# A change to a kernel

A Trainium2 kernel in Tile. Each change is traced through the code before it is run; then its result is given, and at the end why.

## The inputs

From the reference program:

~~~python
D_MODEL = 2048
BATCH = 1
SEQ = 512
DEPTH = 1
GRID_W = 64
CTX_LEN = 256
HG_WIDTH = 1024
HY_WIDTH = D_MODEL - HG_WIDTH
HG_HEAD_DIM = 128
HG_HEADS = HG_WIDTH // HG_HEAD_DIM
HG_ROW_HEADS = HG_HEADS // 2
CHUNK = 64
SHORT_CONV = 3
N_BANDS = 16
FILTER_EMB = 1 + 2 * N_BANDS
FILTER_HIDDEN = 64
FILTER_TARGET = 1e-2
FAST_DECAY_PCT = 0.3
SLOW_DECAY_PCT = 1.5
FILTER_SHIFT = 0.05
D_FF = 4 * D_MODEL
N_MOD = 6
PROJ_WIDTH = 5 * HG_WIDTH + 3 * HY_WIDTH
EPS = 1e-6
kernel_name = "hgrn2_hyena_parallel_prefix_block"
_drawn_inputs = setup_inputs
def setup_inputs(seed: int = 0) -> dict:
    key = jax.random.key(seed)
    ks = jax.random.split(key, 24)
    nrm = lambda k, shape, scale: scale * jax.random.normal(k, shape, jnp.float32)
    return {
        "x": nrm(ks[0], (BATCH, SEQ, D_MODEL), 1.0),
        "c": nrm(ks[1], (BATCH, D_MODEL), 1.0),
        "ctx": nrm(ks[2], (BATCH, CTX_LEN, D_MODEL), 1.0),
        "c_ctx": nrm(ks[3], (D_MODEL,), 1.0),
        "w_ada": nrm(ks[4], (DEPTH, D_MODEL, N_MOD * D_MODEL), 0.5 * D_MODEL ** -0.5),
        "b_ada": nrm(ks[5], (DEPTH, N_MOD * D_MODEL), 0.02),
        "norm1_g": 1.0 + nrm(ks[6], (DEPTH, D_MODEL), 0.05),
        "w_in": nrm(ks[7], (DEPTH, D_MODEL, PROJ_WIDTH), D_MODEL ** -0.5),
        "hgrn_lb_logits": nrm(ks[8], (2, DEPTH + 1, HG_WIDTH), 0.5),
        "hgrn_norm_g": 1.0 + nrm(ks[9], (DEPTH, HG_WIDTH), 0.05),
        "hy_conv_w": nrm(ks[10], (DEPTH, SHORT_CONV, 3 * HY_WIDTH), SHORT_CONV ** -0.5),
        "hy_conv_b": nrm(ks[11], (DEPTH, 3 * HY_WIDTH), 0.02),
        "flt_w1": nrm(ks[12], (DEPTH, FILTER_EMB, FILTER_HIDDEN), FILTER_EMB ** -0.5),
        "flt_b1": nrm(ks[13], (DEPTH, FILTER_HIDDEN), 0.1),
        "flt_freq": 1.0 + nrm(ks[14], (DEPTH, FILTER_HIDDEN), 0.05),
        "flt_w2": nrm(ks[15], (DEPTH, FILTER_HIDDEN, FILTER_HIDDEN), FILTER_HIDDEN ** -0.5),
        "flt_b2": nrm(ks[16], (DEPTH, FILTER_HIDDEN), 0.1),
        "flt_w3": nrm(ks[17], (DEPTH, FILTER_HIDDEN, 2 * HY_WIDTH), FILTER_HIDDEN ** -0.5),
        "hy_bias": nrm(ks[18], (DEPTH, HY_WIDTH), 0.5),
        "w_out": nrm(ks[19], (DEPTH, D_MODEL, D_MODEL), D_MODEL ** -0.5),
        "norm2_g": 1.0 + nrm(ks[20], (DEPTH, D_MODEL), 0.05),
        "w_mlp1": nrm(ks[21], (DEPTH, D_MODEL, D_FF), D_MODEL ** -0.5),
        "w_mlp2": nrm(ks[22], (DEPTH, D_FF, D_MODEL), D_FF ** -0.5),
        "final_norm_g": 1.0 + nrm(ks[23], (D_MODEL,), 0.05),
    }
def setup_inputs(seed=0):
    import zlib
    import numpy as np
    out = dict(_drawn_inputs(seed))
    spreads = {}
    factors = {'ctx': 8.0,
     'c_ctx': 8.0,
     'hgrn_norm_g': 8.0,
     'hy_conv_b': 3.914,
     'flt_freq': 4.067,
     'norm2_g': 3.552}
    for name, (base, spread) in spreads.items():
        noise = np.random.default_rng([zlib.crc32(name.encode()), seed]).standard_normal(out[name].shape)
        drawn = base * np.exp(spread * noise) if base else spread * noise
        out[name] = __import__('jax').numpy.asarray(drawn.astype(out[name].dtype))
    for name, factor in factors.items():
        out[name] = (out[name] * factor).astype(out[name].dtype)
    return out
~~~

## The kernel

This version passes the check below. Parts that the changes do not touch are left out, as marked.

~~~python
import math
import numpy as np
import concourse.bacc as _bacc
import concourse.bass as bass
from concourse import mybir
from concourse.bass_utils import run_bass_kernel_spmd
from concourse.masks import make_identity
from concourse.tile import TileContext
F32 = mybir.dt.float32
F32R = mybir.dt.float32r
BF16 = mybir.dt.bfloat16
U32 = mybir.dt.uint32
AF = mybir.ActivationFunctionType
ALU = mybir.AluOpType
P = 128
L = 512
LC = 256
D = 2048
KB = D // P
W = 1024
H = 8
DFF = 8192
CH = 64
NCH = L // CH
EPS = 1e-6
RAW, WB = 3, 3
MISC_QUEUE = "scalar"
NPRE, PRE_CTX = 2, 0
DVE_ROWS = (1, 3, 5)
FILTER_AT = {0: (0, 1, 2, 3)}
def constants():
    f = np.float32
    pos = np.arange(L, dtype=f)[:, None]
    t = pos / f(L - 1)
    bands = np.linspace(1e-4, 15, 16, dtype=f)[None, :]
    ang = bands * f(2.0 * math.pi) * pos / f(L)
    z = np.concatenate([t, np.cos(ang), -np.sin(ang)], axis=-1).astype(f)
    order = np.concatenate([np.arange(0, L, 2), np.arange(1, L, 2)])
    z_t = np.ascontiguousarray(z[order].T)
    neg_t = np.ascontiguousarray(-t[order, 0].reshape(4, P).T)
    delta = np.abs(np.linspace(math.log(1e-2) / 1.5, math.log(1e-2) / 0.3, W)).astype(f)[None]
    j = np.arange(256)[:, None].astype(np.float64)
    m = np.arange(256)[None, :].astype(np.float64)
    ae = math.pi * (2 * m + 1) * (2 * j) / 1024
    ao = math.pi * (2 * m + 1) * (2 * j + 1) / 1024
    mats = np.stack([np.cos(ae), np.cos(ao), np.sin(ae), np.sin(ao), np.cos(ae).T, np.sin(ae).T])
    mats = np.ascontiguousarray(mats.reshape(6, 2, P, 256).transpose(2, 0, 1, 3)).astype(f)
    a = np.arange(CH)
    tri = np.zeros((P, 2, P), np.uint32)
    for i in range(2):
        sl = slice(i * CH, (i + 1) * CH)
        tri[sl, 0, sl] = a[:, None] <= a[None, :]
        tri[sl, 1, sl] = a[:, None] >= a[None, :]
    return {"k_zt": z_t, "k_negt": neg_t, "k_delta": delta, "k_mats": mats, "k_tri": tri}
class Stop(Exception):
    pass
def build(nc, tc, A, out, dbg=None, stop=None):
    stack = []
    try:
        body(nc, tc, A, out, stack, dbg or {}, stop)
    except Stop:
        pass
    while stack:
        stack.pop()[1].__exit__(None, None, None)
def body(nc, tc, A, out, stack, dbg, stop):
    act, vec, pe, dma = nc.scalar, nc.vector, nc.tensor, nc.sync.dma_start
    mdma = getattr(nc, MISC_QUEUE).dma_start
    right = "right"
    tt = lambda o, x, y, op: vec.tensor_tensor(out=o, in0=x, in1=y, op=op)
    def pool(name, bufs=1, **kw):
        p = tc.tile_pool(name=name, bufs=bufs, **kw)
        t = p.__enter__()
        stack.append((name, p))
        return t
    def close(name):
        i = next(i for i, (n, _) in enumerate(stack) if n == name)
        stack.pop(i)[1].__exit__(None, None, None)
    def dump(name, ap):
        if name in dbg:
            dma(dbg[name], ap)
    def check(name):
        if stop == name:
            raise Stop
    w_ada, w_in, w_out = A["w_ada"][0], A["w_in"][0], A["w_out"][0]
    w1, w2 = A["w_mlp1"][0], A["w_mlp2"][0]
    GP = pool("G")
    PS = pool("PS", space=bass.MemoryType.PSUM)
    DR = pool("DR", space=bass.MemoryType.DRAM)
    def bank(i):
        return PS.tile([P, 512], F32, tag=f"b{i}", name=f"bank{i}")
    mixs = [DR.tile([P, 512], F32, name=f"mixs{i}") for i in range(16)]
    kscr = [DR.tile([P, 4 * 512], F32, name=f"kscr{i}") for i in range(4)]
    qscr = [DR.tile([P, 512], F32, name=f"qscr{i}") for i in range(NPRE)]
    gscr = [DR.tile([P, 512], F32, name=f"gscr{i}") for i in range(NPRE)]
    grow = DR.tile([2, D], F32, name="grow")
    ident = GP.tile([P, P], F32, name="ident")
    make_identity(nc, ident)
    ones = GP.tile([P, P], F32, name="ones")
    vec.memset(ones, 1.0)
    eps = GP.tile([P, 1], F32, name="eps")
    vec.memset(eps, EPS)
    MP = pool("M", side=right)
    mat = MP.tile([P, 2, 4, 2, 256], F32R, name="mat")
    AP_ = pool("A")
    WP = pool("W")
    HP = pool("H", side=right)
    def wraw():
        return WP.tile([P, 1024], F32, tag="raw", bufs=RAW, name="raw")
    def wsplit(raw, n=1024):
        hi = WP.tile([P, 1024], F32R, tag="whi", bufs=WB, name="whi")
        lo = WP.tile([P, 1024], F32R, tag="wlo", bufs=WB, name="wlo")
        act.copy(hi[:, :n], raw[:, :n])
        tt(lo[:, :n], raw[:, :n], hi[:, :n].bitcast(F32), ALU.subtract)
        return hi, lo
    class Stream:
        def __init__(self, items, la=RAW, sa=WB - 1):
            self.items, self.la, self.sa, self.side = items, la, sa, None
            self.raw, self.sp, self.nl, self.ns, self.n = {}, {}, 0, 0, 0
        def advance(self):
            while self.nl < min(len(self.items), self.n + self.la + 1):
                t = wraw()
                ap = self.items[self.nl]
                dma(t.rearrange("p (k n) -> p k n", n=ap.shape[1]), ap.rearrange("(k p) n -> p k n", p=P))
                self.raw[self.nl] = t
                self.nl += 1
            while self.ns < min(self.nl, self.n + self.sa + 1):
                self.sp[self.ns] = wsplit(self.raw.pop(self.ns))
                self.ns += 1
        def get(self):
            self.advance()
            hi, lo = self.sp.pop(self.n)
            n = self.items[self.n].shape[1]
            self.n += 1
            if self.side:
                self.side()
            return (t.rearrange("p (k n) -> p k n", n=n) for t in (hi, lo))
    class Side:
        def __init__(self, tasks, total):
            self.tasks, self.rate, self.due = list(tasks), len(tasks) / total, 0.0
        def __call__(self):
            self.due += self.rate
            while self.due >= 1.0 and self.tasks:
                self.tasks.pop(0)()
                self.due -= 1.0
        def flush(self):
            while self.tasks:
                self.tasks.pop(0)()
    def mm3(ps, wh, wl, xh, xl, start, stop_):
        pe.matmul(ps, wh, xh, start=start, stop=False, skip_group_check=True)
        pe.matmul(ps, wh, xl, start=False, stop=False, skip_group_check=True)
        pe.matmul(ps, wl, xh, start=False, stop=stop_, skip_group_check=True)
    def rsqrt_small(v, scale, pl, tag, add=EPS):
        n = v.shape[1]
        m = pl.tile([P, n], F32, tag=tag + "rm", name=tag + "rm")
        q = pl.tile([P, n], F32, tag=tag + "rq", name=tag + "rq")
        vec.tensor_scalar(out=m, in0=v, scalar1=scale, scalar2=add, op0=ALU.mult, op1=ALU.add)
        act.activation(out=v, in_=m, func=AF.Sqrt)
        vec.reciprocal(v, v)
        tt(q, v, v, ALU.mult)
        tt(q, q, m, ALU.mult)
        vec.tensor_scalar(out=q, in0=q, scalar1=-0.5, scalar2=1.5, op0=ALU.mult, op1=ALU.add)
        tt(v, v, q, ALU.mult)
    def make_u(u, xp, t, scale, bias):
        act.activation(out=t, in_=xp, func=AF.Identity, scale=scale, bias=bias)
        act.copy(u[:, 0], t)
        tt(u[:, 1], t, u[:, 0].bitcast(F32), ALU.subtract)
    c16 = HP.tile([P, 2, 16], F32, name="c16")
    dma(c16[:, 0], A["c"][0].rearrange("(p k) -> p k", k=16))
    dma(c16[:, 1], A["c_ctx"].rearrange("(p k) -> p k", k=16))
    sil = GP.tile([P, 16, 2], F32, name="sil")
    sig = HP.tile([P, 2, 16], F32, name="sig")
    act.activation(out=sig, in_=c16, func=AF.Sigmoid)
    for i in range(2):
        tt(sil[:, :, i], sig[:, i], c16[:, i], ALU.mult)
    def ada_view(k0, nk, c0, n):
        return w_ada.rearrange("(p k) n -> p k n", k=16)[:, k0:k0 + nk, c0:c0 + n]
    ring = [("wa", HP, 2), ("raw", WP, RAW), ("whi", WP, WB), ("wlo", WP, WB)]
    slots = [(t, p, n) for t, p, n in ring for _ in range(n)]
    nslot = [0]
    def load_wa(p):
        r = []
        for i in range(8):
            t, pl, n = slots[nslot[0] % len(slots)]
            nslot[0] += 1
            wa = pl.tile([P, 2, 2, 256], F32, tag=t, bufs=n, name="wa")
            for j in range(2):
                dma(wa[:, :, j, :], ada_view(i * 2, 2, j * D + p * 256, 256))
            r.append(wa)
        return r
    was = {0: load_wa(0)}
    def rows_to_cols(name, parts):
        n = sum(p.shape[0] for p in parts)
        st = HP.tile([P, P], F32, tag="vst", bufs=2, name="vst")
        r = 0
        for ap in parts:
            dma(st[r:r + ap.shape[0], :], ap)
            r += ap.shape[0]
        ps = bank(7)
        pe.transpose(ps[:, 0:n], st[0:n, :], ident[0:n, 0:n])
        t = GP.tile([P, n], F32, name=name)
        vec.tensor_copy(out=t, in_=ps[:, 0:n])
        return t
    rw = lambda ap: ap.rearrange("(r p) -> r p", p=P)
    v1 = rows_to_cols("v1", [rw(A["b_ada"][0]), rw(A["norm1_g"][0]), rw(A["norm2_g"][0])])
    bada, g1n, g2n = v1[:, 0:96], v1[:, 96:112], v1[:, 112:128]
    xs = []
    ss = HP.tile([P, 4], F32, name="ss")
    for i in range(4):
        t = HP.tile([P, D], F32, tag=f"x{i}", name=f"x{i}")
        dma(t, A["x"][0][i * P:(i + 1) * P, :])
        xs.append(t)
    for i in range(4):
        jk = AP_.tile([P, D], BF16, tag=f"A{8 + i}", name="junk")
        act.activation(out=jk, in_=xs[i], func=AF.Square, accum_out=ss[:, i:i + 1])
    rsqrt_small(ss, 1.0 / D, HP, "x")
    for i in range(4):
        act.activation(out=xs[i], in_=xs[i], func=AF.Copy, scale=ss[:, i:i + 1])
    MAGIC = 1.5 * 2.0 ** 23
    C1 = 6.28125
    C2 = 2.0 * math.pi - 6.28125
    PI = float(np.float32(3.1415925))
    rnf = GP.tile([P, 8], F32, name="rnf")
    flt = {}
    def ga(shape=(P, 512)):
        return WP.tile(list(shape), F32, tag="ga", bufs=3, name="ga")
    def gacc(shape=(P, 512)):
        return WP.tile(list(shape), F32, tag="gacc", bufs=1, name="gacc")
    def load_mat(dst, j, i):
        m = ga()
        mdma(m, A["k_mats"][:, i].rearrange("p a b -> p (a b)"))
        h_, l_ = (dst[:, s, j].rearrange("p a b -> p (a b)") for s in range(2))
        act.copy(h_, m)
        tt(l_, m, h_.bitcast(F32), ALU.subtract)
    def filter_mlp():
        zt = ga((33, 512))
        mdma(zt, A["k_zt"])
        fw1 = HP.tile([33, 64], F32, name="fw1")
        mdma(fw1, A["flt_w1"][0])
        fw2 = HP.tile([64, 64], F32, name="fw2")
        mdma(fw2, A["flt_w2"][0])
        fv = HP.tile([64, 3], F32, name="fv")
        for i, n in enumerate(("flt_b1", "flt_b2", "flt_freq")):
            mdma(fv[:, i:i + 1], A[n][0].rearrange("(p o) -> p o", o=1))
        negt = HP.tile([P, 4], F32, name="negt")
        mdma(negt, A["k_negt"])
        def sine_layer(w, rhs, bias, h):
            ps = bank(5)
            pe.matmul(ps[0:64, :], w, rhs, start=True, stop=True)
            y, n = ga((64, 512)), ga((64, 512))
            vec.tensor_scalar(out=y, in0=ps[0:64, :], scalar1=bias, scalar2=fv[:, 2:3], op0=ALU.add, op1=ALU.mult)
            vec.tensor_scalar(out=n, in0=y, scalar1=1.0 / (2.0 * math.pi), scalar2=MAGIC, op0=ALU.mult, op1=ALU.add)
            vec.tensor_scalar(out=n, in0=n, scalar1=-MAGIC, scalar2=None, op0=ALU.add)
            vec.scalar_tensor_tensor(out=y, in0=n, scalar=-C1, in1=y, op0=ALU.mult, op1=ALU.add)
            vec.scalar_tensor_tensor(out=y, in0=n, scalar=-C2, in1=y, op0=ALU.mult, op1=ALU.add)
            vec.tensor_scalar(out=y, in0=y, scalar1=PI, scalar2=-PI, op0=ALU.min, op1=ALU.max)
            act.activation(out=h, in_=y, func=AF.Sin)
            return h
        h1 = sine_layer(fw1, zt, fv[:, 0:1], gacc((64, 512)))
        h2 = sine_layer(fw2, h1, fv[:, 1:2], HP.tile([64, 512], F32, name="h2"))
        w3 = []
        for j in range(2):
            t = AP_.tile([64, 2, 2, 256], F32, tag=f"A{14 + j}", name="w3")
            for s in range(2):
                mdma(t[:, :, s], A["flt_w3"][0][:, s * W + j * 512:s * W + j * 512 + 512].rearrange("p (g c) -> p g c", g=2))
            w3.append(t)
        dl = AP_.tile([P, W], F32, tag="A13", name="dl")
        mdma(dl, A["k_delta"].broadcast_to([P, W]))
        flt.update(h2=h2, negt=negt, w3=w3, dl=dl)
    def forward(banks, q, ut):
        ps = bank(banks[q])
        for m in range(2):
            for jt in range(2):
                ms = slice(m * P, (m + 1) * P)
                mm3(ps[:, m * 256:(m + 1) * 256], mat[:, 0, q, jt, ms], mat[:, 1, q, jt, ms],
                    ut[:, jt, 0], ut[:, jt, 1], m == 0 and jt == 0, jt == 1)
        return ps
    def filter_group(g):
        c0 = g * 256
        w3, dl = flt["w3"][g // 2][:, g % 2], flt["dl"][:, c0:c0 + 256]
        hbr = HP.tile([1, 2, 256], F32, tag="hbr", name="hbr")
        mdma(hbr[:, 0], A["hy_bias"][:, c0:c0 + 256])
        fs, sq = [], []
        for par in range(2):
            f = HP.tile([P, 2, 2, 256], F32, tag=f"ff{par}", name="ff")
            for jt in range(2):
                i = 2 * par + jt
                ps = bank(4 + i)
                pe.matmul(ps, flt["h2"][:, i * P:(i + 1) * P], w3.rearrange("p a b -> p (a b)"), start=True, stop=True)
                e = ga((P, 256))
                act.activation(out=e, in_=dl, func=AF.Exp, scale=flt["negt"][:, i:i + 1])
                vec.scalar_tensor_tensor(out=f[:, jt], in0=e.unsqueeze(1).broadcast_to([P, 2, 256]), scalar=0.05,
                                         in1=ps.rearrange("p (s c) -> p s c", s=2), op0=ALU.add, op1=ALU.mult)
            if par == 0:
                vec.memset(f[0:1, 0, 1, :], 0.0)
            s2 = HP.tile([P, 2, 512], F32, tag=f"fs{par}", name="fsq")
            act.activation(out=s2, in_=f.rearrange("p j s c -> p j (s c)"), func=AF.Square)
            fs.append(f)
            sq.append(s2)
        tt(sq[0], sq[0], sq[1], ALU.add)
        ps = bank(5)
        for jt in range(2):
            pe.matmul(ps[0:2, :], ones[:, 0:2], sq[0][:, jt], start=jt == 0, stop=jt == 1)
        sr = HP.tile([1, 256], F32, tag="sr", name="sr")
        act.copy(sr, ps[0:1, 256:512])
        tt(sr, ps[0:1, 0:256], sr, ALU.add)
        ps = bank(6)
        for b in range(2):
            pe.matmul(ps[:, 2 * b:2 * b + 2], sr[0:1, b * P:(b + 1) * P], ones[0:1, 0:2], start=True, stop=True)
        vec.tensor_copy(out=rnf[:, 2 * g:2 * g + 2], in_=ps[:, 0:4].rearrange("p (b t) -> p b t", t=2)[:, :, 0])
        act.activation(out=hbr[:, 1], in_=sr, func=AF.Sqrt)
        tt(hbr[:, 0], hbr[:, 0], hbr[:, 1], ALU.mult)
        tt(fs[0][0:1, 0, 0, :], fs[0][0:1, 0, 0, :], hbr[:, 0], ALU.add)
        kv = kscr[g].rearrange("p (a b) -> p a b", a=4)
        sc = 1.0 / 512
        for s, op in ((0, ALU.add), (1, ALU.subtract)):
            tl = []
            for par in range(2):
                d_ = HP.tile([P, 2, 2, 256], F32R, tag=f"fs{par}", name="fsd")
                t = gacc((P, 2, 256))
                tt(t, fs[par][:, :, 0], fs[par][:, :, 1], op)
                act.copy(d_[:, :, 0], t)
                tt(d_[:, :, 1], t, d_[:, :, 0].bitcast(F32), ALU.subtract)
                tl.append(d_)
            bs = ga()
            act.activation(out=bs, in_=forward((4, 5, 6, 7), 2 * s + 1, tl[1]), func=AF.Copy, scale=sc)
            a = forward((4, 5, 6, 7), 2 * s, tl[0])
            kt = HP.tile([P, 2, 512], F32, tag="fk", name="kt")
            vec.scalar_tensor_tensor(out=kt[:, 0], in0=a, scalar=sc, in1=bs, op0=ALU.mult, op1=ALU.add)
            vec.scalar_tensor_tensor(out=kt[:, 1], in0=a, scalar=sc if s == 0 else -sc, in1=bs, op0=ALU.mult,
                                     op1=ALU.subtract if s == 0 else ALU.add)
            mdma(kv[:, s::2], kt)
    sh1 = GP.tile([P, KB], F32, name="sh1")
    gn1 = GP.tile([P, KB], F32, name="gn1")
    csh = GP.tile([P, KB], F32, name="csh")
    cgn = GP.tile([P, KB], F32, name="cgn")
    pick = HP.tile([P, 3], F32, name="pick")
    vec.memset(pick, 0.0)
    vec.memset(pick[:, 1:2], 1.0)
    uT = []
    def mod_pair(p):
        w_ = was.pop(p)
        accs = [HP.tile([P, 512], F32, tag=f"acc{i}", name="acc") for i in range(2)]
        gm = bank(p % 2)
        first = True
        for i in range(8):
            for r in range(2):
                kk = 2 * i + r
                if i in DVE_ROWS:
                    w = w_[i][:, r].rearrange("p a n -> p (a n)")
                    for c in range(2):
                        s = sil[:, kk, c:c + 1]
                        if kk == 2 * DVE_ROWS[0]:
                            vec.tensor_scalar(out=accs[c], in0=w, scalar1=s, scalar2=None, op0=ALU.mult)
                        else:
                            vec.scalar_tensor_tensor(out=accs[c], in0=w, scalar=s, in1=accs[c],
                                                     op0=ALU.mult, op1=ALU.add)
                    continue
                pe.matmul(gm[0:2, :], sil[:, kk], w_[i][:, r].rearrange("p a n -> p (a n)"),
                          start=first, stop=False)
                first = False
        for c in range(2):
            pe.matmul(gm[0:2, :], pick[:, 1 - c:3 - c], accs[c], start=False, stop=c == 1)
        row = HP.tile([2, 512], F32, tag="row", name="row")
        act.copy(row, gm[0:2, :])
        gm = bank(p % 2)
        for j in range(4):
            pe.transpose(gm[:, 2 * j:2 * j + 2], row[:, j * P:(j + 1) * P], ident[0:2, 0:2])
        gv = gm[:, 0:8].rearrange("p (j t) -> p j t", t=2)
        k2 = slice(2 * p, 2 * p + 2)
        for c, (sh, gn) in enumerate(((sh1, gn1), (csh, cgn))):
            tt(sh[:, k2], gv[:, 0:2, c], bada[:, k2], ALU.add)
            tmp = HP.tile([P, 2], F32, tag="tmp2", bufs=2, name="tmp2")
            tt(tmp, gv[:, 2:4, c], bada[:, 16 + 2 * p:18 + 2 * p], ALU.add)
            vec.scalar_tensor_tensor(out=gn[:, k2], in0=tmp, scalar=1.0, in1=g1n[:, k2], op0=ALU.add, op1=ALU.mult)
    for i in range(4):
        load_mat(mat, i, i)
    filter_mlp()
    for p in range(8):
        if p + 1 < 8:
            was[p + 1] = load_wa(p + 1)
        mod_pair(p)
        for kb in (2 * p, 2 * p + 1):
            xp = bank(2 + kb % 2)
            for i in range(4):
                pe.transpose(xp[:, i * P:(i + 1) * P], xs[i][:, kb * P:(kb + 1) * P], ident)
            u = AP_.tile([P, 2, 512], F32R, tag=f"A{kb}", name=f"uT{kb}")
            make_u(u, xp, HP.tile([P, 512], F32, tag="ut", bufs=2, name="ut"),
                   gn1[:, kb:kb + 1], sh1[:, kb:kb + 1])
            uT.append(u)
        for g in FILTER_AT.get(p, ()):
            filter_group(g)
    rsqrt_small(rnf, 1.0, HP, "n", 0.0)
    v2 = rows_to_cols("v2", [rw(A["hgrn_norm_g"][0]), rw(A["hy_conv_b"][0]),
                             A["hgrn_lb_logits"].rearrange("a b (h p) -> (a b h) p", p=P)])
    gain, cb, lbl = v2[:, 0:8], v2[:, 8:32], v2[:, 32:64]
    v3 = rows_to_cols("v3", [A["hy_conv_w"][0].rearrange("j (r p) -> (j r) p", p=P)])
    cw = v3.rearrange("p (j r) -> p j r", j=3)
    lb = GP.tile([P, 2, H], F32, name="lb")
    omlb = GP.tile([P, 2, H], F32, name="omlb")
    l4 = lbl.rearrange("p (a b h) -> p a b h", a=2, b=2)
    lmx = HP.tile([P, 2, H], F32, name="lmx")
    le = HP.tile([P, 2, 2, H], F32, name="le")
    tt(lmx, l4[:, :, 0], l4[:, :, 1], ALU.max)
    for b in range(2):
        tt(le[:, :, b], l4[:, :, b], lmx, ALU.subtract)
    act.activation(out=le, in_=le, func=AF.Exp)
    tt(lmx, le[:, :, 0], le[:, :, 1], ALU.add)
    vec.reciprocal(lmx, lmx)
    tt(lb, le[:, :, 0], lmx, ALU.mult)
    vec.tensor_scalar(out=omlb, in0=lb, scalar1=-1.0, scalar2=1.0, op0=ALU.mult, op1=ALU.add)
    dump("sh1", sh1)
    dump("gn1", gn1)
    for g in range(4):
        if f"K{g}" in dbg:
            dma(dbg[f"K{g}"], kscr[g])
    check("head")
    close("H")
    def gemv(col0, fin, row):
        st = {}
        def task(i):
            def run():
                g = ga()
                dma(g, ada_view(i, 1, col0, 512)[:, 0])
                if i == 0:
                    st["acc"] = gacc()
# ... lines 426 to 443 left out
    def mod_vec(name, six, norm=None):
        v = GP.tile([P, KB], F32, name=name)
        tasks = []
        for q in range(4):
            sl = slice(4 * q, 4 * q + 4)
            def fin(ps, sl=sl):
                tt(v[:, sl], ps, bada[:, six * 16 + sl.start:six * 16 + sl.stop], ALU.add)
                if norm is not None:
                    vec.scalar_tensor_tensor(out=v[:, sl], in0=v[:, sl], scalar=1.0, in1=norm[:, sl],
                                             op0=ALU.add, op1=ALU.mult)
            tasks += gemv(six * D + q * 512, fin, False)
        return v, tasks
    def mod_row(r, six):
        tasks = []
        for q in range(4):
            c0 = six * D + q * 512
            def fin(ps, c0=c0, q=q):
                b = ga((1, 512))
                mdma(b, A["b_ada"][:, c0:c0 + 512])
                tt(b, ps, b, ALU.add)
                mdma(grow[r:r + 1, q * 512:(q + 1) * 512], b)
            tasks += gemv(c0, fin, True)
        return tasks
    sh2, t3 = mod_vec("sh2", 3)
    gn2, t4 = mod_vec("gn2", 4, g2n)
    gem_lat = mod_row(0, 2) + t3 + t4 + mod_row(1, 5)
    def half_cols(w, c0, halves=(0, 1)):
        return [w[hf * W:(hf + 1) * W, c0:c0 + P] for hf in halves]
    def pairs(w, rows, c0):
        return [w[r:r + 256, c0:c0 + 512] for r in rows]
    items = []
    for g in range(4):
        for n in range(6):
            items += half_cols(w_in, (5 + n // 2) * W + (2 * g + n % 2) * P)
    n_hy = len(items)
    for h in range(NPRE):
        for part in (0, 4):
            items += half_cols(w_in, part * W + h * P)
    n_pre = len(items) - n_hy
    for h in range(H):
        for part in (1, 2, 3) + ((0, 4) if h >= NPRE else ()):
            items += half_cols(w_in, part * W + h * P)
    n_hg = len(items) - n_hy - n_pre
    y_rows, a_rows = range(W, D, 256), range(0, W, 256)
# ... lines 488 to 490 left out
    for c in range(8):
        for f in (2 * c, 2 * c + 1):
            items += pairs(w1, range(0, D, 256), f * 512)
        for rep in range(1 if c < 7 else 2):
            for ng in range(4):
                items += pairs(w2, range(c * W, (c + 1) * W, 256), ng * 512)
    S = Stream(items)
    def project(ps, rhs):
        for hf in range(2):
            hi, lo = S.get()
            for k in range(8):
                kb = hf * 8 + k
                mm3(ps, hi[:, k], lo[:, k], rhs[kb][:, 0], rhs[kb][:, 1], kb == 0, kb == KB - 1)
    YP = pool("Y", side=right)
    def yt(tag, shape=(P, 512), dt=F32, bufs=1):
        return YP.tile(list(shape), dt, tag=tag, bufs=bufs, name=tag)
    def conv(ps, blk, tag, bufs):
        o = yt(tag, bufs=bufs)
        act.activation(out=o, in_=ps, func=AF.Identity, scale=cw[:, 1, blk:blk + 1], bias=cb[:, blk:blk + 1])
        vec.scalar_tensor_tensor(out=o[:, 1:], in0=ps[:, :511], scalar=cw[:, 0, blk:blk + 1], in1=o[:, 1:],
                                 op0=ALU.mult, op1=ALU.add)
        vec.scalar_tensor_tensor(out=o[:, :511], in0=ps[:, 1:], scalar=cw[:, 2, blk:blk + 1], in1=o[:, :511],
                                 op0=ALU.mult, op1=ALU.add)
        return o
    def hy_evac(g, n, ps, cv, ueo):
        typ, b = n // 2, n % 2
        blk = 2 * g + b
        cv.append(conv(ps, typ * 8 + blk, ("vc", "x1c", "x0c")[typ], (2, 2, 4)[typ]))
        if typ != 1:
            return
        u = cv[b]
        tt(u, u, cv[n], ALU.mult)
        ps = bank(7)
        for par in range(2):
            for jt in range(2):
                i = 2 * par + jt
                o0 = jt * 256 + par
                pe.transpose(ps[:, i * P:(i + 1) * P], u[:, o0:o0 + 255:2], ident)
        pv = ps.rearrange("p (a j c) -> p a j c", a=2, j=2)
        sl = slice(b * P, (b + 1) * P)
        for par, d_ in enumerate(ueo):
            act.copy(d_[:, :, 0, sl], pv[:, par])
            tt(d_[:, :, 1, sl], pv[:, par], d_[:, :, 0, sl].bitcast(F32), ALU.subtract)
        dump(f"u{blk}", u)
    S.side = Side(gem_lat, len(items) - 8 * 4 - 8 * 32 - 16 - 8)
    mati = YP.tile([P, 2, 2, 2, 256], F32R, name="mati")
    for i in range(2):
        load_mat(mati, i, 4 + i)
    nb = 0
    for g in range(4):
        cv = []
        ueo = yt("ue", (P, 2, 2, 256), F32R), yt("uo", (P, 2, 2, 256), F32R)
        for n in range(6):
            ps = bank(nb % 3)
            nb += 1
            project(ps, uT)
            hy_evac(g, n, ps, cv, ueo)
        kt = yt("K", (P, 4, 512))
        mdma(kt.rearrange("p a b -> p (a b)"), kscr[g])
        a, b, c, d = (forward((3, 4, 5, 6), q, ueo[q % 2]) for q in range(4))
        bs, ds = yt("bs"), yt("ds")
        act.copy(bs, b)
        act.copy(ds, d)
        ur, urp, us, usp = (yt(t) for t in ("ur", "urp", "us", "usp"))
        tt(ur, a, bs, ALU.add)
        tt(urp, a, bs, ALU.subtract)
        tt(us, c, ds, ALU.add)
        tt(usp, ds, c, ALU.subtract)
        q1, q1p, q2 = (yt(t) for t in ("q1", "q1p", "q2"))
        def cmul(r, s, kr, ti, o):
            tt(o, r, kr, ALU.mult)
            tt(q2, s, ti, ALU.mult)
            tt(o, o, q2, ALU.subtract)
            tt(r, r, ti, ALU.mult)
            tt(s, s, kr, ALU.mult)
            tt(r, r, s, ALU.add)
        cmul(ur, us, kt[:, 0], kt[:, 1], q1)
        cmul(urp, usp, kt[:, 2], kt[:, 3], q1p)
        pq = []
        for i, (o, x, y, op) in enumerate(((bs, q1, q1p, ALU.add), (ds, ur, urp, ALU.subtract),
                                           (us, q1, q1p, ALU.subtract), (usp, ur, urp, ALU.add))):
            tt(o, x, y, op)
            t = yt(f"pq{i}", (P, 2, 512), F32R)
            act.copy(t[:, 0], o)
            tt(t[:, 1], o, t[:, 0].bitcast(F32), ALU.subtract)
            pq.append(t)
        for b in range(2):
            ps = bank(3 + b)
            first = True
            for par in range(2):
                o = ps[:, par * 256:(par + 1) * 256]
                for cs in range(2):
                    wt = pq[2 * par + cs]
                    mt, mi = (mati, cs) if par == 0 else (mat, 2 * cs + 1)
                    for m in range(2):
                        sl = slice(m * 256 + b * P, m * 256 + (b + 1) * P)
                        mm3(o, wt[:, 0, sl], wt[:, 1, sl], mt[:, 0, mi, m], mt[:, 1, mi, m],
                            first, cs == 1 and m == 1)
                        first = False
            blk = 2 * g + b
            x0 = cv[4 + b].rearrange("p (j a) -> p a j", a=2)
            vec.scalar_tensor_tensor(out=x0, in0=ps.rearrange("p (a j) -> p a j", a=2), scalar=rnf[:, blk:blk + 1],
                                     in1=x0, op0=ALU.mult, op1=ALU.mult)
            mdma(mixs[8 + blk], cv[4 + b])
            dump(f"y{blk}", cv[4 + b])
    check("hyena")
    close("Y")
    close("M")
    QP = pool("Q", side=right)
    def qt_(tag, shape=(P, 512), dt=F32, bufs=1):
        return QP.tile(list(shape), dt, tag=tag, bufs=bufs, name=tag)
    uc = [qt_(f"uc{kb}", (P, 2, LC), F32R) for kb in range(KB)]
    msk = qt_("msk", (P, 513))
    vec.memset(msk, 1.0)
    vec.memset(msk[:, 0:513:CH], 0.0)
    tri = qt_("tri", (P, 2, P), U32)
    mdma(tri, A["k_tri"])
    stm = [qt_(f"stm{i}") for i in range(2)]
    for t in stm:
        vec.memset(t, 0.0)
    nbank = [0]
    def lat_bank():
        nbank[0] += 1
        return bank(nbank[0] % 2)
    def view(ap, h):
        return ap.rearrange("p (r c) -> p c r", r=8) if h >= H // 2 else ap
    def pview(ap, h):
        return ap.rearrange("p (c r) -> p c r", r=8) if h >= H // 2 else ap
    def query(h):
        ps = lat_bank()
        project(ps, uT)
        q_ = qt_("q")
        act.copy(pview(q_, h), view(ps, h))
        return q_
    def gate(h):
        ps = lat_bank()
        project(ps, uT)
        gs = qt_("gs")
        act.activation(out=gs, in_=ps, func=AF.Sigmoid)
        tt(gs, gs, ps, ALU.mult)
        return gs
# ... lines 632 to 657 left out
    def project2(ps, pc):
        for hf in range(2):
            hi, lo = S.get()
            for k in range(10):
                kb = hf * 8 + k
                if k < 8:
                    mm3(ps, hi[:, k], lo[:, k], uT[kb][:, 0], uT[kb][:, 1], kb == 0, kb == KB - 1)
                if k >= 2:
                    mm3(pc, hi[:, k - 2], lo[:, k - 2], uc[kb - 2][:, 0], uc[kb - 2][:, 1], kb == 2, kb == KB + 1)
    ones_ctx = ones[:, 0:1].broadcast_to([P, LC - 1])
    mix = {}
    def head(h):
# ... lines 670 to 713 left out
        ps, pc = lat_bank(), bank(2)
# ... lines 715 to 719 left out
        def to_tokens(src, tag, n, eng):
            tp = bank(7)
            for i in range(n):
                pe.transpose(tp[:, i * P:(i + 1) * P], src(i), ident)
            t = qt_(tag, (P, n, P))
            eng(t.rearrange("p n e -> p (n e)"), tp[:, 0:n * P])
            return t
# ... lines 727 to 797 left out
        vec.scalar_tensor_tensor(out=rs_, in0=o, scalar=gain[:, h:h + 1], in1=rs_, op0=ALU.mult, op1=ALU.mult)
# ... lines 799 to 808 left out
        mix[h] = AP_.tile([P, 2, 512], F32R, tag=f"A{h}", name=f"mix{h}")
# ... lines 810 to 817 left out
    YM = pool("YM", side=right)
    RP = pool("R", side=right)
    EP = pool("E", side=right)
    for kb in list(range(8, 16)) + list(range(H - 1)):
        r = EP.tile([P, 512], F32, tag="mx", bufs=3, name="mx")
        mdma(r, mixs[kb])
        pl, tg = (YM, f"ym{kb}") if kb >= 8 else (AP_, f"A{kb}")
        t = pl.tile([P, 2, 512], F32R, tag=tg, name=f"mix{kb}")
# ... lines 826 to 829 left out
    for i in range(4):
        t = RP.tile([P, D], F32, tag=f"x1_{i}", name=f"x1_{i}")
        mdma(t, A["x"][0][i * P:(i + 1) * P, :])
        x1.append(t)
    gr = RP.tile([P, D], F32, tag="gr", name="g1row")
    mdma(gr, grow[0:1, :].broadcast_to([P, D]))
    ss2 = RP.tile([P, 4, 4], F32, name="ss2")
    def residual(pl, ps, i, ng, ssq):
        sl = slice(ng * 512, (ng + 1) * 512)
        t = pl.tile([P, 512], F32, tag="t", bufs=2, name="t")
        tt(t, ps, gr[:, sl], ALU.mult)
        tt(x1[i][:, sl], x1[i][:, sl], t, ALU.add)
        if ssq is not None:
            jk = pl.tile([P, 512], BF16, tag="jk", name="jk")
            act.activation(out=jk, in_=x1[i][:, sl], func=AF.Square, accum_out=ssq[:, i, ng:ng + 1])
    def rstd(pl, v, n, tag):
        for w in (2, 1):
            tt(v[:, :, 0:w], v[:, :, 0:w], v[:, :, w:2 * w], ALU.add)
        r = pl.tile([P, n], F32, tag=tag, name=tag)
        vec.tensor_copy(out=r, in_=v[:, :, 0])
        rsqrt_small(r, 1.0 / D, pl, tag)
        return r
# ... lines 852 to 871 left out
    for kb in range(KB):
        if kb % 4 == 0:
            xn = []
            for i in range(4):
                t = EP.tile([P, 512], F32, tag=f"xn{i}", name="xn")
# ... lines 877 to 879 left out
        xp = bank(4 + kb % 4)
        for i in range(4):
            pe.transpose(xp[:, i * P:(i + 1) * P], xn[i][:, (kb % 4) * P:(kb % 4 + 1) * P], ident)
        u = AP_.tile([P, 2, 512], F32R, tag=f"A{kb}", name=f"u2_{kb}")
        make_u(u, xp, EP.tile([P, 512], F32, tag="mx", bufs=3, name="u2t"), gn2[:, kb:kb + 1], sh2[:, kb:kb + 1])
# ... lines 885 to 891 left out
    FP = pool("F", side=right)
    gr = RP.tile([P, D], F32, tag="gr", name="g2row")
    mdma(gr, grow[1:2, :].broadcast_to([P, D]))
    fr = FP.tile([P, D], F32, name="fnrow")
    mdma(fr, A["final_norm_g"].rearrange("(o n) -> o n", o=1).broadcast_to([P, D]))
    ss3 = FP.tile([P, 4, 4], F32, name="ss3")
    hh, grp = [None] * 8, 0
    def final(i0):
        r = rstd(FP, ss3[:, i0:i0 + 2], 2, f"r3{i0}")
        for ng in range(4):
            for i in range(2):
                sl = slice(ng * 512, (ng + 1) * 512)
                t = x1[i0 + i][:, sl]
                vec.scalar_tensor_tensor(out=t, in0=t, scalar=r[:, i:i + 1], in1=fr[:, sl], op0=ALU.mult, op1=ALU.mult)
                dma(out[0, (i0 + i) * P:(i0 + i + 1) * P, sl], t)
    for c in range(8):
        for half in range(2):
# ... lines 909 to 917 left out
            for f in range(4):
                i = 4 * half + f
                r = FP.tile([P, 512], F32, tag="r", bufs=2, name="r")
                act.activation(out=r, in_=psb[f], func=AF.Relu)
                tt(r, r, r, ALU.mult)
                t = YM.tile([P, 2, 512], F32R, tag=f"ym{8 + i}", name=f"h{i}")
# ... lines 924 to 945 left out
def kernel(**inputs):
# ... lines 947 to 949 left out
    aps = {k: nc.dram_tensor(f"{k}_dram", a.shape, mybir.dt.from_np(a.dtype), kind="ExternalInput").ap()
           for k, a in arrays.items()}
    out = nc.dram_tensor("out_0_dram", [1, L, D], F32, kind="ExternalOutput").ap()
# ... lines 953 to 959 left out
~~~

## The check

Each version is built for the chip and then run in the instruction-level simulator with its race detector on. The run must end, and the outputs must be finite and agree with the reference within bounds. A version can fail by a data race, a semaphore race, a deadlock, NaN or inf, wrong values, a read of memory that it has not written, or a refusal by the build. The simulator fills memory that was never written with NaN and refuses most reads of bytes that still belong to an earlier tile. Tile gives a tile its slot at its first write; tiles of one tag take their slots in the order in which the code first writes them, while other ready work may be reordered; a deadlock over slots is found when the kernel is built.

## Change 1, to the kernel above

~~~diff
--- before.py
+++ after.py
@@ -26,7 +26,6 @@
 RAW, WB = 3, 3
 MISC_QUEUE = "scalar"
 NPRE, PRE_CTX = 2, 0
-DVE_ROWS = (1, 3, 5)
 FILTER_AT = {0: (0, 1, 2, 3)}
 def constants():
     f = np.float32
@@ -167,7 +166,8 @@
     c16 = HP.tile([P, 2, 16], F32, name="c16")
     dma(c16[:, 0], A["c"][0].rearrange("(p k) -> p k", k=16))
     dma(c16[:, 1], A["c_ctx"].rearrange("(p k) -> p k", k=16))
-    sil = GP.tile([P, 16, 2], F32, name="sil")
+    sil = GP.tile([P, 16, 32], F32, name="sil")
+    vec.memset(sil, 0.0)
     sig = HP.tile([P, 2, 16], F32, name="sig")
     act.activation(out=sig, in_=c16, func=AF.Sigmoid)
     for i in range(2):
@@ -175,7 +175,7 @@
     def ada_view(k0, nk, c0, n):
         return w_ada.rearrange("(p k) n -> p k n", k=16)[:, k0:k0 + nk, c0:c0 + n]
     ring = [("wa", HP, 2), ("raw", WP, RAW), ("whi", WP, WB), ("wlo", WP, WB)]
-    slots = [(t, p, n) for t, p, n in ring for _ in range(n)]
+    slots = [(t, p, n) for t, p, n in ring for _ in range(min(n, 2))]
     nslot = [0]
     def load_wa(p):
         r = []
@@ -187,7 +187,14 @@
                 dma(wa[:, :, j, :], ada_view(i * 2, 2, j * D + p * 256, 256))
             r.append(wa)
         return r
-    was = {0: load_wa(0)}
+    def load_k(p):
+        raw = wraw()
+        rv = raw[:, 0:768].rearrange("p (k n) -> p k n", k=2)
+        r = slice(2 * p * P, (2 * p + 2) * P)
+        for o, c0, n in ((0, 5 * W, 256), (256, 6 * W, P)):
+            dma(rv[:, :, o:o + n], w_in[r, c0:c0 + n].rearrange("(k p) n -> p k n", p=P))
+        return raw
+    was, wks = {0: load_wa(0)}, {}
     def rows_to_cols(name, parts):
         n = sum(p.shape[0] for p in parts)
         st = HP.tile([P, P], F32, tag="vst", bufs=2, name="vst")
@@ -195,7 +202,7 @@
         for ap in parts:
             dma(st[r:r + ap.shape[0], :], ap)
             r += ap.shape[0]
-        ps = bank(7)
+        ps = bank(1)
         pe.transpose(ps[:, 0:n], st[0:n, :], ident[0:n, 0:n])
         t = GP.tile([P, n], F32, name=name)
         vec.tensor_copy(out=t, in_=ps[:, 0:n])
@@ -244,7 +251,7 @@
         negt = HP.tile([P, 4], F32, name="negt")
         mdma(negt, A["k_negt"])
         def sine_layer(w, rhs, bias, h):
-            ps = bank(5)
+            ps = bank(2)
             pe.matmul(ps[0:64, :], w, rhs, start=True, stop=True)
             y, n = ga((64, 512)), ga((64, 512))
             vec.tensor_scalar(out=y, in0=ps[0:64, :], scalar1=bias, scalar2=fv[:, 2:3], op0=ALU.add, op1=ALU.mult)
@@ -277,14 +284,12 @@
     def filter_group(g):
         c0 = g * 256
         w3, dl = flt["w3"][g // 2][:, g % 2], flt["dl"][:, c0:c0 + 256]
-        hbr = HP.tile([1, 2, 256], F32, tag="hbr", name="hbr")
-        mdma(hbr[:, 0], A["hy_bias"][:, c0:c0 + 256])
         fs, sq = [], []
         for par in range(2):
             f = HP.tile([P, 2, 2, 256], F32, tag=f"ff{par}", name="ff")
             for jt in range(2):
                 i = 2 * par + jt
-                ps = bank(4 + i)
+                ps = bank(2 + i % 3)
                 pe.matmul(ps, flt["h2"][:, i * P:(i + 1) * P], w3.rearrange("p a b -> p (a b)"), start=True, stop=True)
                 e = ga((P, 256))
                 act.activation(out=e, in_=dl, func=AF.Exp, scale=flt["negt"][:, i:i + 1])
@@ -297,19 +302,16 @@
             fs.append(f)
             sq.append(s2)
         tt(sq[0], sq[0], sq[1], ALU.add)
-        ps = bank(5)
+        ps = bank(3)
         for jt in range(2):
             pe.matmul(ps[0:2, :], ones[:, 0:2], sq[0][:, jt], start=jt == 0, stop=jt == 1)
         sr = HP.tile([1, 256], F32, tag="sr", name="sr")
         act.copy(sr, ps[0:1, 256:512])
         tt(sr, ps[0:1, 0:256], sr, ALU.add)
-        ps = bank(6)
+        ps = bank(4)
         for b in range(2):
             pe.matmul(ps[:, 2 * b:2 * b + 2], sr[0:1, b * P:(b + 1) * P], ones[0:1, 0:2], start=True, stop=True)
         vec.tensor_copy(out=rnf[:, 2 * g:2 * g + 2], in_=ps[:, 0:4].rearrange("p (b t) -> p b t", t=2)[:, :, 0])
-        act.activation(out=hbr[:, 1], in_=sr, func=AF.Sqrt)
-        tt(hbr[:, 0], hbr[:, 0], hbr[:, 1], ALU.mult)
-        tt(fs[0][0:1, 0, 0, :], fs[0][0:1, 0, 0, :], hbr[:, 0], ALU.add)
         kv = kscr[g].rearrange("p (a b) -> p a b", a=4)
         sc = 1.0 / 512
         for s, op in ((0, ALU.add), (1, ALU.subtract)):
@@ -322,8 +324,8 @@
                 tt(d_[:, :, 1], t, d_[:, :, 0].bitcast(F32), ALU.subtract)
                 tl.append(d_)
             bs = ga()
-            act.activation(out=bs, in_=forward((4, 5, 6, 7), 2 * s + 1, tl[1]), func=AF.Copy, scale=sc)
-            a = forward((4, 5, 6, 7), 2 * s, tl[0])
+            act.activation(out=bs, in_=forward((2, 3, 4, 2), 2 * s + 1, tl[1]), func=AF.Copy, scale=sc)
+            a = forward((2, 3, 4, 2), 2 * s, tl[0])
             kt = HP.tile([P, 2, 512], F32, tag="fk", name="kt")
             vec.scalar_tensor_tensor(out=kt[:, 0], in0=a, scalar=sc, in1=bs, op0=ALU.mult, op1=ALU.add)
             vec.scalar_tensor_tensor(out=kt[:, 1], in0=a, scalar=sc if s == 0 else -sc, in1=bs, op0=ALU.mult,
@@ -333,38 +335,23 @@
     gn1 = GP.tile([P, KB], F32, name="gn1")
     csh = GP.tile([P, KB], F32, name="csh")
     cgn = GP.tile([P, KB], F32, name="cgn")
-    pick = HP.tile([P, 3], F32, name="pick")
-    vec.memset(pick, 0.0)
-    vec.memset(pick[:, 1:2], 1.0)
+    pick = HP.tile([P, 2], F32, name="pick")
+    vec.tensor_copy(out=pick, in_=ident[:, 0:2])
+    for j in range(1, 4):
+        tt(pick, pick, ident[:, 32 * j:32 * j + 2], ALU.add)
     uT = []
     def mod_pair(p):
         w_ = was.pop(p)
-        accs = [HP.tile([P, 512], F32, tag=f"acc{i}", name="acc") for i in range(2)]
-        gm = bank(p % 2)
-        first = True
-        for i in range(8):
-            for r in range(2):
-                kk = 2 * i + r
-                if i in DVE_ROWS:
-                    w = w_[i][:, r].rearrange("p a n -> p (a n)")
-                    for c in range(2):
-                        s = sil[:, kk, c:c + 1]
-                        if kk == 2 * DVE_ROWS[0]:
-                            vec.tensor_scalar(out=accs[c], in0=w, scalar1=s, scalar2=None, op0=ALU.mult)
-                        else:
-                            vec.scalar_tensor_tensor(out=accs[c], in0=w, scalar=s, in1=accs[c],
-                                                     op0=ALU.mult, op1=ALU.add)
-                    continue
-                pe.matmul(gm[0:2, :], sil[:, kk], w_[i][:, r].rearrange("p a n -> p (a n)"),
-                          start=first, stop=False)
-                first = False
-        for c in range(2):
-            pe.matmul(gm[0:2, :], pick[:, 1 - c:3 - c], accs[c], start=False, stop=c == 1)
-        row = HP.tile([2, 512], F32, tag="row", name="row")
-        act.copy(row, gm[0:2, :])
-        gm = bank(p % 2)
+        gm = bank(0)
+        for kk in range(16):
+            j = kk % 4
+            pe.matmul(gm[32 * j:32 * j + 32, :], sil[:, kk], w_[kk // 2][:, kk % 2].rearrange("p a n -> p (a n)"),
+                      start=kk < 4, stop=kk >= 12, skip_group_check=True)
+        row = HP.tile([P, 512], F32, tag="row", name="row")
+        act.copy(row, gm)
+        gm = bank(0)
         for j in range(4):
-            pe.transpose(gm[:, 2 * j:2 * j + 2], row[:, j * P:(j + 1) * P], ident[0:2, 0:2])
+            pe.matmul(gm[:, 2 * j:2 * j + 2], row[:, j * P:(j + 1) * P], pick, start=True, stop=True)
         gv = gm[:, 0:8].rearrange("p (j t) -> p j t", t=2)
         k2 = slice(2 * p, 2 * p + 2)
         for c, (sh, gn) in enumerate(((sh1, gn1), (csh, cgn))):
@@ -375,26 +362,35 @@
     for i in range(4):
         load_mat(mat, i, i)
     filter_mlp()
+    kacc = [bank(5 + i) for i in range(3)]
+    wks[0] = load_k(0)
     for p in range(8):
         if p + 1 < 8:
             was[p + 1] = load_wa(p + 1)
+            wks[p + 1] = load_k(p + 1)
         mod_pair(p)
         for kb in (2 * p, 2 * p + 1):
-            xp = bank(2 + kb % 2)
+            xp = bank(1)
             for i in range(4):
                 pe.transpose(xp[:, i * P:(i + 1) * P], xs[i][:, kb * P:(kb + 1) * P], ident)
             u = AP_.tile([P, 2, 512], F32R, tag=f"A{kb}", name=f"uT{kb}")
             make_u(u, xp, HP.tile([P, 512], F32, tag="ut", bufs=2, name="ut"),
                    gn1[:, kb:kb + 1], sh1[:, kb:kb + 1])
             uT.append(u)
+        hi, lo = (t[:, 0:768].rearrange("p (k n) -> p k n", k=2) for t in wsplit(wks.pop(p), 768))
+        for k in range(2):
+            kb = 2 * p + k
+            for i in range(3):
+                sl = slice(i * P, (i + 1) * P)
+                mm3(kacc[i], hi[:, k, sl], lo[:, k, sl], uT[kb][:, 0], uT[kb][:, 1], kb == 0, kb == KB - 1)
         for g in FILTER_AT.get(p, ()):
             filter_group(g)
     rsqrt_small(rnf, 1.0, HP, "n", 0.0)
     v2 = rows_to_cols("v2", [rw(A["hgrn_norm_g"][0]), rw(A["hy_conv_b"][0]),
                              A["hgrn_lb_logits"].rearrange("a b (h p) -> (a b h) p", p=P)])
     gain, cb, lbl = v2[:, 0:8], v2[:, 8:32], v2[:, 32:64]
-    v3 = rows_to_cols("v3", [A["hy_conv_w"][0].rearrange("j (r p) -> (j r) p", p=P)])
-    cw = v3.rearrange("p (j r) -> p j r", j=3)
+    v3 = rows_to_cols("v3", [A["hy_conv_w"][0].rearrange("j (r p) -> (j r) p", p=P), rw(A["hy_bias"][0])])
+    cw, hb = v3[:, 0:72].rearrange("p (j r) -> p j r", j=3), v3[:, 72:80]
     lb = GP.tile([P, 2, H], F32, name="lb")
     omlb = GP.tile([P, 2, H], F32, name="omlb")
     l4 = lbl.rearrange("p (a b h) -> p a b h", a=2, b=2)
@@ -473,7 +469,7 @@
         return [w[r:r + 256, c0:c0 + 512] for r in rows]
     items = []
     for g in range(4):
-        for n in range(6):
+        for n in range(3 if g == 0 else 0, 6):
             items += half_cols(w_in, (5 + n // 2) * W + (2 * g + n % 2) * P)
     n_hy = len(items)
     for h in range(NPRE):
@@ -515,7 +511,7 @@
     def hy_evac(g, n, ps, cv, ueo):
         typ, b = n // 2, n % 2
         blk = 2 * g + b
-        cv.append(conv(ps, typ * 8 + blk, ("vc", "x1c", "x0c")[typ], (2, 2, 4)[typ]))
+        cv.append(conv(ps, typ * 8 + blk, ("vc", "x1c", "x0c")[typ], (4, 2, 4)[typ]))
         if typ != 1:
             return
         u = cv[b]
@@ -532,6 +528,7 @@
             act.copy(d_[:, :, 0, sl], pv[:, par])
             tt(d_[:, :, 1, sl], pv[:, par], d_[:, :, 0, sl].bitcast(F32), ALU.subtract)
         dump(f"u{blk}", u)
+        act.activation(out=u, in_=u, func=AF.Copy, scale=hb[:, blk:blk + 1])
     S.side = Side(gem_lat, len(items) - 8 * 4 - 8 * 32 - 16 - 8)
     mati = YP.tile([P, 2, 2, 2, 256], F32R, name="mati")
     for i in range(2):
@@ -541,9 +538,12 @@
         cv = []
         ueo = yt("ue", (P, 2, 2, 256), F32R), yt("uo", (P, 2, 2, 256), F32R)
         for n in range(6):
-            ps = bank(nb % 3)
-            nb += 1
-            project(ps, uT)
+            if g == 0 and n < 3:
+                ps = kacc[n]
+            else:
+                ps = bank(nb % 3)
+                nb += 1
+                project(ps, uT)
             hy_evac(g, n, ps, cv, ueo)
         kt = yt("K", (P, 4, 512))
         mdma(kt.rearrange("p a b -> p (a b)"), kscr[g])
@@ -588,9 +588,10 @@
                             first, cs == 1 and m == 1)
                         first = False
             blk = 2 * g + b
-            x0 = cv[4 + b].rearrange("p (j a) -> p a j", a=2)
-            vec.scalar_tensor_tensor(out=x0, in0=ps.rearrange("p (a j) -> p a j", a=2), scalar=rnf[:, blk:blk + 1],
-                                     in1=x0, op0=ALU.mult, op1=ALU.mult)
+            u = cv[b].rearrange("p (j a) -> p a j", a=2)
+            vec.scalar_tensor_tensor(out=u, in0=ps.rearrange("p (a j) -> p a j", a=2), scalar=rnf[:, blk:blk + 1],
+                                     in1=u, op0=ALU.mult, op1=ALU.add)
+            tt(cv[4 + b], cv[4 + b], cv[b], ALU.mult)
             mdma(mixs[8 + blk], cv[4 + b])
             dump(f"y{blk}", cv[4 + b])
     check("hyena")
~~~

### Trace

1. Hunks in order.
- `DVE_ROWS` goes.
- `sil` grows from [P,16,2] to [P,16,32], with a memset to 0.
- `slots` takes at most 2 per tag, so 8 in all.
- `load_k` and `wks` are new: tag `raw`, `w_in` columns 5W..5W+256 and 6W..6W+128.
- Banks: `rows_to_cols` 7→1; `sine_layer` 5→2; filter 4..7→2..4.
- `hbr` is removed, so the bias is no longer in the filter.
- `pick` is [P,2]; `mod_pair` uses four column strips of bank 0, then four small matmuls.
- `kacc` takes banks 5, 6, 7 across the p loop; `xp` uses bank 1.
- `v3` has 80 columns, with `hb` the last 8.
- `items` drops three projections; `vc` has 4 buffers; `u` is scaled by `hb` and added at the end.

2. Names. Does anything still read a removed name? `DVE_ROWS`, `hbr` and `accs` have no printed reader. The printed reader of `sil` is `mod_pair`. `gemv` is left out and must read `sil` too; how it indexes is not visible, so nothing is concluded there.

3. `sil` contents. The memset covers all 32 columns, and `tt(sil[:, :, i], ...)` then fills columns 0 and 1. Both are vector writes to a tracked tile, so Tile orders them. Each `sil[:, kk]` is [128,32], fully written.

4. `mod_pair`, strips. kk=0 writes `gm[0:32]` with start, kk=1 `gm[32:64]`, kk=2 `gm[64:96]`, kk=3 `gm[96:128]`. kk=4 returns to strip 0 without start; kk=15 ends strip 3. Does the start of kk=1 clear strip 0's bits, making kk=4 overwrite? The Trainium skill's PSUM page limits the zero region to the bank times the 32-partition quadrants written, so strip 0 keeps its bits. Is concurrency of four strips in one bank a collision? That page quotes a ban for different row tiles; here K=128 in every matmul, so only column tiles differ, and those may share a bank on disjoint partitions. Starts 0, 32, 64, 96 are the legal column positions. Closed.

5. The fold. `act.copy(row, gm)` reads [128,512], all of it written. `pick` starts as `ident[:, 0:2]` and adds `ident[:, 32:34]`, `64:66`, `96:98`, so pick[32j+c, c]=1. `pe.matmul(gm[:, 2 * j:2 * j + 2], row[...], pick)` gives the sum over strips of row c, for 128 columns: the same [P,2] that the transpose gave. Four starts hit one bank, yet each group is one matmul in disjoint columns, and a start clears bits, not data. The second `bank(0)` waits for the copy. Rows 2..31 of a strip are zeros and have weight 0.

6. Weight rows. `w_[kk // 2][:, kk % 2]` is row kk of the `(p k)` view, matching `ada_view(i * 2, 2, ...)`. Sum over 16 kk is complete: 4 per strip.

7. Slot order, a deadlock? Tag `raw`, 3 slots: a0, b0, k0; then a1, b1, k1. a1 and b1 need a0 and b0, freed by `mod_pair(0)`; k1 needs k0, freed by `wsplit` at p=0. Tag `whi`: a0, b0, a1 fill three; b1 and split0 need a0 and b0, both freed by `mod_pair(0)`, which depends only on load 0. Then a2 and b2 need split0 (freed by the p=0 `mm3`) or a1/b1 (freed by `mod_pair(1)`); split1 takes one more of these. `mod_pair(1)` needs load 1 alone. A middle trip p=3: split3 follows load 4, whose slots come from load 3 and split2, both already consumable. At p=7 nothing is loaded and `wks.pop(7)` empties the dict. No cycle; `wlo` is alike. The writers wait on matmuls later in the code, but that work is ready and may go ahead.

8. `load_k` shapes. `raw[:, 0:768]` is [P,2,384]; pieces 0:256 and 256:384 cover it. `wsplit(..., 768)` reads just those and writes `[:, :768]`, and the view takes `t[:, 0:768]`. No unwritten byte. Rows 2pP..(2p+2)P with kb=2p+k match `uT[kb]`. Columns: n=0 is 5W, n=1 is 5W+128, n=2 is 6W, equal to the dropped `half_cols` entries for g=0.

9. `kacc` banks. Held from p=0 to `hy_evac` n=2. Does any printed code write banks 5..7 between? Filter uses `2 + i % 3`, 3, 4 and `(2, 3, 4, 2)`; `rows_to_cols` bank 1; `xp` bank 1; `mod_pair` bank 0. None. In the hyena loop n=0..2 call no `S.get`, so no `Side` task runs before `kacc` is read. At n=2, `conv` reads bank 7 first and then `ps = bank(7)` is a new tile whose transposes wait for that release; the transposes need `u`, which needs only `conv`. No cycle. Start falls at kb==0 only, stop at kb==15.

10. Filter banks. i=3 reuses bank 2 after `f[:, 0]` of i=0 reads it. In s=1, q=3 uses bank 2 after both `kt` lines read `a`. Each is released by an earlier instruction.

11. Bias algebra. Formerly tap 0 gained bias·sqrt(sr), and the final scale by `rnf` = 1/sqrt(sr) left bias·u. Now y = (ps·rnf + hb·u)·x0. `u` is scaled after the transposes read it, an order Tile tracks. `u` is time ordered, and `"p (j a) -> p a j"` pairs with ps `(a j)`, as x0 had. The last `tt` multiplies contiguous tiles. `hb[:, blk]` comes from rows 72..79 of the transpose, all loaded by DMA. `vc` holds 2 live per g; 4 slots suffice.

12. Stream count. `n_hy` follows `len(items)`, 42 instead of 48, and the loop calls `project` 21 times, two gets each: 42.

13. Space in Y, bytes per partition. M 16384; A 16·4096=65536; W 9·4096+3·2048+2048=45056. Y: vc 8192, x1c 4096, x0c 8192, ue/uo 8192, mati 8192, K 8192, bs/ds 4096, ur..usp 8192, q's 6144, pq 16384, total 79872. Sum 206848. Printed G: 512+512+32+2048+512+32+256+256+320+64+64+128=4736. Total 211584 against about 208 KiB: about 1,200 left. It fits on printed lines; small tiles in `gemv` cannot be added. H phase loses 6 KiB (`acc`, `hbr`) and gains about 2 KiB in G, so it shrinks. Q's total cannot be formed, and G adds about 1952 there.

14. Weighing. No fault survives. The riskiest new access is the interleaved strip accumulation in bank 0, closed by `start=kk < 4` per quadrant; next is the long-held `kacc[2]` in bank 7, closed by `conv` reading it before `bank(7)` is rewritten. The residual doubt is SBUF space in phases partly unseen. The forecast is a pass.

Verdict before the run: it passes the check (chance of passing: 82 in 100).

### Result

The version passed the check.

## Why change 1 passed

A near version read memory that it had not written, or went out of bounds:

~~~text
RuntimeError: Attempt to read data for sbuf tensor raw_254 (id: 58) accessed memory that's partially uninitialized
~~~

From that version to this one:

~~~diff
--- before.py
+++ after.py
@@ -106,9 +106,9 @@
     def wraw():
         return WP.tile([P, 1024], F32, tag="raw", bufs=RAW, name="raw")
-    def wsplit(raw):
+    def wsplit(raw, n=1024):
         hi = WP.tile([P, 1024], F32R, tag="whi", bufs=WB, name="whi")
         lo = WP.tile([P, 1024], F32R, tag="wlo", bufs=WB, name="wlo")
-        act.copy(hi, raw)
-        tt(lo, raw, hi.bitcast(F32), ALU.subtract)
+        act.copy(hi[:, :n], raw[:, :n])
+        tt(lo[:, :n], raw[:, :n], hi[:, :n].bitcast(F32), ALU.subtract)
         return hi, lo
     class Stream:
@@ -190,5 +190,5 @@
     def load_k(p):
         raw = wraw()
-        rv = raw.rearrange("p (k n) -> p k n", k=2)
+        rv = raw[:, 0:768].rearrange("p (k n) -> p k n", k=2)
         r = slice(2 * p * P, (2 * p + 2) * P)
         for o, c0, n in ((0, 5 * W, 256), (256, 6 * W, P)):
@@ -378,5 +378,5 @@
                    gn1[:, kb:kb + 1], sh1[:, kb:kb + 1])
             uT.append(u)
-        hi, lo = (t.rearrange("p (k n) -> p k n", k=2) for t in wsplit(wks.pop(p)))
+        hi, lo = (t[:, 0:768].rearrange("p (k n) -> p k n", k=2) for t in wsplit(wks.pop(p), 768))
         for k in range(2):
             kb = 2 * p + k
~~~

The place that most easily breaks is the partly filled `raw` tile of `load_k`. Its two DMAs write 256 and 128 columns for each of two k blocks, 768 of the tile's 1024 columns. With `raw[:, 0:768].rearrange("p (k n) -> p k n", k=2)` each block is 384 wide, so the written columns are exactly 0 to 767. `wsplit(wks.pop(p), 768)` then copies and subtracts only `[:, :n]`, and the consumer views `t[:, 0:768]` with the same stride.

The near version viewed the whole tile as two blocks of 512. Columns 384 to 511 and 896 to 1023 stayed unwritten, 256 in all, while `act.copy(hi, raw)` and the subtraction read all 1024. The message names a `raw` tensor, `raw_254`, as "partially uninitialized", which fits this read. It does not say which instruction; the copy is likely, as the subtraction also needs `hi`. The deciding rule, that a read of unwritten bytes is refused, comes from the check and the message.

The matmuls there used only `sl` up to column 384, so the gaps would not have entered `kacc`; a chip run of it is not run. `Stream` keeps the default `n=1024`, and its printed item shapes, `[1024, 128]` and `[256, 512]`, fill the tile.

The trace in hindsight. Step 8 decided it: it matched the 768 written columns with the 768 that `wsplit` reads and with the consumer's view. Step 14 ranked the bank 0 strips as riskiest instead, a matter of emphasis. The space sums recount to 211584 of about 212,800 bytes, about 1,200 left, on printed tiles. Step 2's remark that `gemv` reads `sil`, and step 13's untotalled Q phase, rested on left-out lines; the pass settles the build's space and the values in the simulator. It does not settle the chip's handling of the four column strips, for which step 4 leans on the Trainium skill's PSUM page.

To carry over. When a pooled tile is filled only in part, compare the columns its DMAs write under their view with the columns every later helper reads, above all a shared helper that took the whole tile before.
